# A change to a kernel

A Trainium2 kernel in Tile. Each change is traced through the code before it is run; then its result is given, and at the end why.

## The inputs

From the reference program:

~~~python
D_MODEL = 1024
BATCH = 1
SEQ = 512
DEPTH = 2
DEC_BATCH = 8
DEC_SEQ = 1
PAST_LEN = 2048
PAGE_SIZE = 128
N_META = 16
N_A_LAYERS = DEPTH // 2
N_B_LAYERS = DEPTH - N_A_LAYERS
SSM_EXPAND = 2
D_INNER = SSM_EXPAND * D_MODEL
SSM_HEAD_DIM = 64
SSM_HEADS = D_INNER // SSM_HEAD_DIM
SSM_GROUPS = 4
SSM_HEADS_PER_GROUP = SSM_HEADS // SSM_GROUPS
SSM_STATE = 128
D_CONV = 4
CONV_DIM = D_INNER + 2 * SSM_GROUPS * SSM_STATE
IN_PROJ_DIM = 2 * D_INNER + 2 * SSM_GROUPS * SSM_STATE + SSM_HEADS
SSD_CHUNK = 128
DIFF_HEADS = 8
DIFF_QK_DIM = 64
DIFF_V_DIM = 2 * DIFF_QK_DIM
ROT_DIM = DIFF_QK_DIM // 4
ROPE_THETA = 500000.0
Q_BLOCK = 128
D_FF = ((8 * D_MODEL + 3 * 256 - 1) // (3 * 256)) * 256
DEEPNORM_ALPHA = (2 * DEPTH) ** 0.25
DEEPNORM_BETA = (8 * DEPTH) ** -0.25
NORM_EPS = 1e-5
kernel_name = "yoco_mamba2_diffattn_decoder_step"
~~~

The reference program's inputs, by name, type and shape:

~~~text
x_prompt: float32 [1, 512, 1024]
x_sample: float32 [8, 1, 1024]
cache_k: float32 [160, 128, 8, 2, 64]
cache_v: float32 [160, 128, 8, 128]
state_ssm: float32 [1, 8, 32, 64, 128]
state_conv: float32 [1, 8, 3, 3072]
page_table: int32 [8, 16]
meta_tokens: float32 [16, 1024]
a_w_in: float32 [1, 1024, 5152]
a_conv_w: float32 [1, 4, 3072]
a_conv_b: float32 [1, 3072]
a_dt_bias: float32 [1, 32]
a_A_log: float32 [1, 32]
a_D: float32 [1, 32]
a_norm_w: float32 [1, 2048]
a_w_out: float32 [1, 2048, 1024]
kv_w_k: float32 [1024, 1024]
kv_w_v: float32 [1024, 1024]
b_w_q: float32 [1, 1024, 1024]
b_lambda: float32 [1, 4, 64]
b_subln_w: float32 [1, 128]
b_w_o: float32 [1, 1024, 1024]
ffn_w_gate: float32 [2, 1024, 2816]
ffn_w_up: float32 [2, 1024, 2816]
ffn_w_down: float32 [2, 2816, 1024]
ln_mix_w: float32 [2, 1024]
ln_mix_b: float32 [2, 1024]
ln_ffn_w: float32 [2, 1024]
ln_ffn_b: float32 [2, 1024]
~~~

## The kernel

This version passes the check below. Parts that the changes do not touch are left out, as marked.

~~~python
import heapq
import math
from contextlib import ExitStack
import numpy as np
import concourse.bass as bass
import concourse.tile as tile
from concourse import mybir
F32 = mybir.dt.float32
F32R = mybir.dt.float32r
BF16 = mybir.dt.bfloat16
I32 = mybir.dt.int32
AF = mybir.ActivationFunctionType
ALU = mybir.AluOpType
AX = mybir.AxisListType.X
PSUM = bass.MemoryType.PSUM
DRAM = bass.MemoryType.DRAM
P = 128
T = 536
NPR = 528
NB = 8
HM = ((0, 268), (268, 268))
FW, FH = ((16, 512),), ((16, 256), (272, 256))
HL = ((16, 260), (276, 260))
HK = ((0, 272), (272, 264))
HQ = ((16, 256), (272, 264))
ALPHA = 4.0 ** 0.25
EPS = 1e-5
LNW = 268
NE = 24
MSP = 15
ES0 = 24
KACT = (6, 7)
AHEAD = {'ln': 200, 'head': 0, 'ssd_group': 300, 'dec_softmax': 0, 'decode': 300, 'conv': 0, 'dec_ssm': -100}
QP, QL = 1.5, 1.0
SWAP = list(range(8, 16)) + list(range(8)) + list(range(16, 32))
Y = (3.0, 4.5, 1.5, 0.2, 2.0)
XBC = [m for g in range(4) for m in (32 + g, 36 + g, *range(16 + 4 * g, 20 + 4 * g))]
LAM0 = 0.8 - 0.6 * math.exp(-0.3)
CH = ((0, 16), (16, 128), (144, 128), (272, 128), (400, 128))
def bc(ap, axis, n):
    a = [list(x) for x in ap.ap]
    a.insert(axis, [0, n])
    return bass.AP(tensor=ap.tensor, offset=ap.offset, ap=a)
class Sched:
    def __init__(self):
        self.t = 0.0
        self.heap = []
        self.n = 0
        self.done = set()
        self.busy = False
    def spawn(self, gen, delay=0.0):
        self.n += 1
        heapq.heappush(self.heap, (self.t + delay, self.n, gen))
        return gen
# ... lines 55 to 70 left out
    def pump(self):
        if self.busy:
            return
        self.busy = True
        while self.heap and self.heap[0][0] <= self.t:
            self._step()
        self.busy = False
    def finish(self, gen):
        assert not self.busy
        self.busy = True
        while id(gen) not in self.done:
            self.t = max(self.t, self.heap[0][0])
            self._step()
        self.busy = False
class Kernel:
    def __init__(self, tc, ins, outs):
        self.tc, self.nc = tc, tc.nc
        self.i, self.o = ins, outs
        self.S = Sched()
        self.S.tc = tc
    def mmr(self, out, l, r, start, stop):
        self.S.t += max(r.free_size(), 256) / 2400.0
        return self.nc.tensor.matmul(out, lhsT=l, rhs=r, start=start, stop=stop)
    def mmf(self, out, l, r, start=True, stop=True, share=1):
        self.S.t += max(4 * r.free_size() / 2400.0, 0.21) / share
        return self.nc.tensor.matmul(out, lhsT=l, rhs=r, start=start, stop=stop)
    def tr(self, out, in_, n):
        self.S.t += 0.11
        return self.nc.tensor.transpose(out, in_, self.ident[:n, :n])
    def ps(self, tag):
        return self.pp.tile([P, 512], F32, tag=tag, name="ps_" + tag)
    def gps(self):
        t = self.ps("g%d" % (self.gi % self.gn))
        self.gi += 1
        return t
    def wplan(self):
        i = self.i
        q = []
        def add(name, m, k0, k1):
            q.append((name, m, k0, k1))
        add("w_dt", 0, 0, 8)
        for m in XBC + list(range(16)):
            add("w_in", m, 0, 8)
        def groups(*gs):
            for g in gs:
                for name, m, parts in g:
                    for k0, k1 in parts:
                        add(name, m, k0, k1)
# ... lines 119 to 140 left out
    def wensure(self, load, split):
        nc = self.nc
        while self.wload < min(load, len(self.wq)):
# ... lines 144 to 146 left out
            raw = self.wpool.tile([P, 8, P], F32, tag="raw", name="raw", bufs=3)
# ... lines 148 to 155 left out
        while self.wsplit < min(split, len(self.wq)):
            raw, n, mw = self.wt[self.wsplit]
            hi = self.wpool.tile([P, 8, P], F32R, tag="whi", name="whi", bufs=4)
            lo = self.wpool.tile([P, 8, P], F32R, tag="wlo", name="wlo", bufs=4)
# ... lines 160 to 165 left out
    def lo_engine(self):
        if self.phase == "attn":
            return self.nc.gpsimd
        return self.nc.vector
    def wget(self, n):
        i = self.wnext
        self.wnext += n
        self.wensure(i + n, i + n)
        out = [self.wt.pop(i + j) for j in range(n)]
        return out
    def wahead(self, n):
        self.wensure(self.wnext + max(n, 3), self.wnext + n)
    def unit(self, ps, chunks, xk, cols, m=P):
        c0, n = cols
        k = 0
        tot = sum(c[2] for c in chunks)
        for hi, lo, kc, mw in chunks:
            for j in range(kc):
# ... lines 184 to 186 left out
                self.mmr(ps[:m, :n], hi[:, j, :mw], xl, False, False)
                self.mmr(ps[:m, :n], lo[:, j, :mw], xh, False, k == tot - 1)
                k += 1
                if j % 2 == 1:
                    self.S.pump()
        self.S.pump()
    def split(self, hi, lo, x):
        self.nc.scalar.copy(hi, x)
        self.nc.vector.tensor_tensor(out=lo, in0=x, in1=hi.bitcast(F32), op=ALU.subtract)
    def ln_shift(self, m, tv, c0, n):
        V, A = self.nc.vector, self.nc.scalar
        kv = self.stat[0][:, c0:c0 + n]
        if m == 0:
            pk = self.ps(self.lnps[0])
            self.mmf(pk[:, :n], self.ones, tv)
            A.activation(kv, pk[:, :n], AF.Copy, scale=1.0 / P)
        V.tensor_tensor(out=tv, in0=tv, in1=kv, op=ALU.subtract)
    def ln_sum(self, m, tv, c0, n, fast, sq=None):
        V, A, G = self.nc.vector, self.nc.scalar, self.nc.gpsimd
        sv, qv = (x[:, c0:c0 + n] for x in self.stat[1:])
        E = V if fast else G
# ... lines 208 to 210 left out
        else:
            own = sq is not None
            sq = sq if own else self.scr(n)
            A.activation(sq, tv, AF.Square)
            (V if fast == 2 else G).tensor_tensor(out=sv, in0=sv, in1=tv, op=ALU.add)
            (V if own else E).tensor_tensor(out=qv, in0=qv, in1=sq, op=ALU.add)
    def ln(self, t3, s2, q2, li, n, hilo=None, xf_out=None, after=None):
        nc = self.nc
        V, A, G = nc.vector, nc.scalar, nc.gpsimd
# ... lines 220 to 223 left out
        md = self.sp.tile([P, 260], F32, tag="ln_md", name="ln_md")[:, :n]
        rs = self.sp.tile([P, 260], F32, tag="ln_rs", name="ln_rs")[:, :n]
        mdi = A.activation(md, pm[:, :n], AF.Copy, scale=1.0 / 1024)
        A.activation(rs, pm[:, :n], AF.Square, scale=1.0 / 1024)
        V.scalar_tensor_tensor(out=rs, in0=pv[:, :n], scalar=1.0 / 1024, in1=rs, op0=ALU.mult, op1=ALU.subtract)
        V.tensor_scalar(out=rs, in0=rs, scalar1=0.0, scalar2=None, op0=ALU.max)
        self.rsqrt(rs, rs, 1.0, mdi)
        for k in range(8):
            if k % 2 == 0:
                t2 = t3[:, k:k + 2, :]
                (G if k >= 4 and n > NE and not self.tight(li) else V).tensor_tensor(
                    out=t2, in0=t2, in1=bc(md, 1, 2), op=ALU.subtract)
                V.tensor_tensor(out=t2, in0=t2, in1=bc(rs, 1, 2), op=ALU.mult)
            w, b = self.lnw[:, li, k:k + 1], self.lnb[:, li, k:k + 1]
            if hilo is not None:
                hi, lo = hilo(k)
                A.activation(hi, t3[:, k, :], AF.Identity, bias=b, scale=w)
            if xf_out is not None:
                xf = xf_out(k)
            else:
                xf = self.sp.tile([P, LNW], F32, tag="lx", name="ln_xf", bufs=2)[:, :n]
            if (hilo is None and k % 2 == 0) or (self.tight(li) and k in KACT):
                A.activation(xf, t3[:, k, :], AF.Identity, bias=b, scale=w)
            else:
                E1 = V if self.tight(li) else G
                E1.tensor_scalar(out=xf, in0=t3[:, k, :], scalar1=w, scalar2=b, op0=ALU.mult, op1=ALU.add)
            if hilo is not None:
                (V if k % 2 == 0 or self.tight(li) else G).tensor_tensor(out=lo, in0=xf, in1=hi.bitcast(F32), op=ALU.subtract)
            if after is not None:
                after(k, xf)
    def lnp(self, t, li, c0, n, **kw):
        return self.ln(t[:, :, c0:c0 + n], self.stat[1][:, c0:c0 + n], self.stat[2][:, c0:c0 + n], li, n, **kw)
    def tight(self, li):
        return li in (1,)
    def rsqrt(self, out, in_, scale, after=None):
        A = self.nc.scalar
        p = out.partition_size()
        l = A.activation(out, in_, AF.Ln, bias=self.eps[:p, :], scale=scale)
        e = A.activation(out, out, AF.Exp, scale=-0.5)
        if after is not None:
            self.lastexp = e
            t = A.preload_act_table_set("natural_log_exp_and_others")
            self.order(after, t)
            self.order(t, l)
    def order(self, first, then):
        self.tc.add_manual_dep(then.ins, first.ins.name,
                               mybir.DependencyInfo(mybir.DependencyClass.NoSync, mybir.DependencyReason.DATA),
                               reason="order")
    def build(self):
        nc, tc = self.nc, self.tc
        with ExitStack() as ctx:
            self.cp = ctx.enter_context(tc.tile_pool(name="const", bufs=1))
            self.wpool = ctx.enter_context(tc.tile_pool(name="wts", bufs=1))
            self.rp = ctx.enter_context(tc.tile_pool(name="regions", bufs=1))
            self.dp = ctx.enter_context(tc.tile_pool(name="scratch", bufs=1, space=DRAM))
            self.pp = ctx.enter_context(tc.tile_pool(name="psum", bufs=1, space=PSUM))
# ... lines 280 to 286 left out
            with tc.tile_pool(name="mixer", bufs=1, side="right") as mp:
                self.mp = mp
                self.mixer()
            with tc.tile_pool(name="rest", bufs=1, side="right") as sp:
                self.sp = sp
                self.rest()
    def region(self, tag, shape, dt, name):
        if tag == "dA":
            return self.sp.tile(shape, dt, tag=tag, name=name)
        return self.rp.tile(shape, dt, tag=tag, name=name)
    def four(self, tag, dt, name):
        a = self.region(tag, [P, 3, T], dt, name)
        return [a[:, j, :] for j in range(3)] + [self.region(tag + "x", [P, T], dt, name + "x")]
    def scr(self, n):
        self.wi += 1
        return self.region(("R4ax", "R4bx")[self.wi % 2], [P, T], F32, "sgw")[:, :n]
    def consts(self):
        nc, i = self.nc, self.i
        cp = self.cp
        def load(name, shape, dt=F32):
            t = cp.tile(shape, dt, name="c_" + name, tag="c_" + name)
            self.later.append((t, i[name]))
            return t
        self.later = []
        self.ident = load("ident", [P, P])
        self.ones = cp.tile([P, P], F32, name="ones", tag="ones")
        nc.gpsimd.memset(self.ones, 1.0)
        self.eps = cp.tile([P, 1], F32, name="eps", tag="eps")
# ... lines 315 to 317 left out
    def mixer(self):
        nc, S, i, mp = self.nc, self.S, self.i, self.mp
        V, A, G = nc.vector, nc.scalar, nc.gpsimd
# ... lines 321 to 331 left out
        def load(name, shape, tag=None):
            t = mp.tile(shape, F32, name="m_" + name, tag=tag or "m_" + name)
            nc.sync.dma_start(out=t, in_=i[name])
            return t
# ... lines 336 to 338 left out
        cst = mp.tile([P, 24, 3, 8], F32, name="cst", tag="raw", bufs=2)
# ... lines 340 to 345 left out
        self.cpre = mp.tile([P, 24, 8], F32, name="cpre", tag="cpre")
        tmp = mp.tile([P, 24, 8], F32, name="ctmp", tag="dt_r")
# ... lines 348 to 351 left out
        self.cv = mp.tile([P, 24, 11], F32, name="cv", tag="cv")
        xk = lambda k: (self.xhi[:, k, :], self.xlo[:, k, :])
        ch = self.wget(1)
        self.dtT = mp.tile([32, T], F32, name="dtT", tag="t1", bufs=1)
        self.wahead(2)
        for c0, n in HM:
            ps = self.gps()
            self.unit(ps, ch, xk, (c0, n), m=32)
            A.copy(self.dtT[:, c0:c0 + n], ps[:32, :n])
        self.Bx = self.four("R4a", F32, "Bx")
        self.Cx = self.four("R4b", F32, "Cx")
        self.xs = [self.region("R2", [P, 8, T], F32, "xs0"), self.region("R3", [P, 8, T], F32, "xs1")]
        self.szE = self.region("R6", [P, 8, T], F32, "szE")
        self.sq = self.cp.tile([P, T], F32, name="sumsq", tag="sumsq")
        self.szs = mp.tile([P, 16, 8], F32, name="szs", tag="szs")
        dtg = S.spawn(self.dt_stage(dtb, alb), 1.5)
        ssd, dec = [], []
        for m in XBC:
            ch = self.wget(1)
            self.wahead(2)
            ci = m - 16
            raw = mp.tile([P, T + 3], F32, tag="raw", name="raw", bufs=2)
            G.memset(raw[:, 0:3], 0.0)
            dst = (self.Bx if ci < 20 else self.Cx)[ci % 4] if ci >= 16 else self.xs[ci // 8][:, ci % 8, :]
            for c0, n in HM:
                ps = self.gps()
                self.unit(ps, ch, xk, (c0, n))
                A.copy(raw[:, 3 + c0:3 + c0 + n], ps[:, :n])
                A.activation(dst[:, c0:c0 + n], ps[:, :n], AF.Identity, bias=self.cb[:, ci:ci + 1],
                             scale=self.cw[:, ci, 3:4])
            A.copy(self.cv[:, ci, :], ps[:, 257:268])
            S.spawn(self.conv(ci, raw, dst), 0.3)
            if ci < 16 and ci % 4 == 3:
                S.finish(dtg)
                prev = ssd[-1] if ssd else None
                ssd.append(self.ssd_group(ci // 4, prev))
                S.spawn(ssd[-1], 5.0)
                dec.append(self.dec_ssm(ci // 4, dec[-1] if dec else None))
                S.spawn(dec[-1], 7.0)
        yhi, ylo = {}, {}
        def part(k):
            return yhi[k // 4][k % 4] if k >= 8 else yhi[0][:, k, :], ylo[k // 8][:, k % 8, :]
        def split_y(k):
            y = self.xs[k // 8][:, k % 8, :]
            hi, lo = part(k)
            w = self.nw[:, k:k + 1]
            y, hi, lo = (x[:, 16:NPR] for x in (y, hi, lo))
            A.activation(hi, y, AF.Copy, scale=w)
            V.scalar_tensor_tensor(out=lo, in0=y, scalar=w, in1=hi.bitcast(F32), op0=ALU.mult, op1=ALU.subtract)
        for m in range(16):
# ... lines 402 to 417 left out
            for c0, n in HM:
                ps = self.gps()
                self.unit(ps, ch, xk, (c0, n))
                A.activation(self.szE[:, m % 4, c0:c0 + n], ps[:, :n], AF.Silu)
            if m < 12:
                G.tensor_scalar(out=self.szs[:, m, :], in0=self.szE[:, m % 4, NPR:], scalar1=1.0, scalar2=0.0,
# ... lines 424 to 427 left out
        st = mp.tile([P, 16, 8], F32, name="ssq", tag="dt_r")
# ... lines 429 to 438 left out
        self.y24 = self.cp.tile([P, 16, 32], F32, name="y24", tag="y24")
        G.memset(self.y24, 0.0)
        for r in range(2):
            b8 = slice(8 * r, 8 * r + 8)
            for d, c0, n in ((0, NPR, 8), (8, 0, 16)):
                V.tensor_tensor(out=self.y24[:, b8, d:d + n], in0=self.xs[r][:, :, c0:c0 + n],
# ... lines 445 to 450 left out
        for c0, n in HM:
            ps = self.ps("a")
            self.mmf(ps[:, :n], self.ones, self.sq[:, c0:c0 + n])
            self.rsqrt(self.rrms[:, c0:c0 + n], ps[:, :n], 1.0 / 2048)
    def conv(self, ci, raw, dst):
        V, A, G = self.nc.vector, self.nc.scalar, self.nc.gpsimd
        w = self.cw
        for k in (2, 1, 0):
            V.scalar_tensor_tensor(out=dst[:, :NPR], in0=raw[:, k:k + NPR], scalar=w[:, ci, k:k + 1],
                                   in1=dst[:, :NPR], op0=ALU.mult, op1=ALU.add)
        V.tensor_tensor(out=dst[:, NPR:], in0=dst[:, NPR:], in1=self.cpre[:, ci, :], op=ALU.add)
        yield 4.0
        A.activation(dst, dst, AF.Silu)
    def gate(self, k, n=NPR):
        V, A, G = self.nc.vector, self.nc.scalar, self.nc.gpsimd
        y = self.xs[k // 8][:, k % 8, :n]
        V.tensor_tensor(out=y, in0=y, in1=self.szE[:, k % 4, :n], op=ALU.mult)
        y = y[:, :NPR]
        if k == 0:
            A.activation(self.sq[:, :NPR], y, AF.Square)
        else:
            t = self.mp.tile([P, NPR], F32, tag="t1", name="gsq", bufs=1)
            A.activation(t, y, AF.Square)
            V.tensor_tensor(out=self.sq[:, :NPR], in0=self.sq[:, :NPR], in1=t, op=ALU.add)
    def dt_stage(self, dtb, alb):
        nc, mp = self.nc, self.mp
        V, A = nc.vector, nc.scalar
        pt = self.ps("a")
        self.tr(pt[:16, 0:32], self.dtT[:, 0:16], 32)
        for c in range(1, 5):
            self.tr(pt[:, 32 * c:32 * c + 32], self.dtT[:, CH[c][0]:CH[c][0] + P], 32)
        self.tr(pt[:8, 160:192], self.dtT[:, NPR:T], 32)
        small = lambda nm: mp.tile([P, 6, 32], F32, name=nm, tag="dt_" + nm)
# ... lines 484 to 487 left out
        V.tensor_tensor(out=x[:, 1:5, :], in0=pt[:, 32:160].rearrange("p (c h) -> p c h", h=32), in1=bc(dtb, 1, 4),
                        op=ALU.add)
        A.activation(alb, alb, AF.Exp)
        e, u, r = small("e"), small("u"), small("r")
        V.scalar_tensor_tensor(out=e, in0=x, scalar=-1.0, in1=x, op0=ALU.mult, op1=ALU.min)
        A.activation(e, e, AF.Exp)
        V.tensor_scalar(out=u, in0=e, scalar1=1.0, scalar2=None, op0=ALU.add)
        A.activation(dt, u, AF.Ln)
# ... lines 496 to 504 left out
        self.acs, self.dec = mp.tile([P, 5, 32], F32, name="acs", tag="dt_x"), mp.tile([P, 5, 32], F32, name="dec", tag="dt_e")
# ... lines 506 to 510 left out
        v3 = lambda ap: ap.rearrange("p (c h) -> p c h", h=32)
        A.copy(self.acs[:, 1:5, :], v3(pb[:, 32:160]))
        A.copy(self.acs[:16, 0, :], pb[:16, 0:32])
        A.activation(self.dec[:, 1:5, :], v3(pb[:, 288:416]), AF.Exp)
        A.activation(self.dec[:16, 0, :], pb[:16, 256:288], AF.Exp)
        V.tensor_tensor(out=self.dec[:, 1:5, :], in0=self.dec[:, 1:5, :], in1=self.dt[:, 1:5, :], op=ALU.mult)
        V.tensor_tensor(out=self.dec[:16, 0, :], in0=self.dec[:16, 0, :], in1=self.dt[:16, 0, :], op=ALU.mult)
        acsT = mp.tile([32, NPR], F32, name="acsT", tag="t1", bufs=1)
# ... lines 519 to 524 left out
        self.scr_acs = self.dp.tile([32, NPR], F32, name="scr_acs", tag="scr_acs")
        self.scr_chk = self.dp.tile([4, 8 * NPR], F32, name="scr_chk", tag="scr_chk")
        s = self.scr_chk
        for c0, n in CH:
            nc.sync.dma_start(out=bass.AP(tensor=s.tensor, offset=s.offset + 8 * c0,
                                          ap=[[8 * NPR, 4], [n, 8], [1, n]]), in_=acsT[:, c0:c0 + n])
        nc.sync.dma_start(out=self.scr_acs, in_=acsT)
        self.acsb = self.region("R5", [P, 8 * NPR], F32, "acsb")
        for c in range(5):
            self.load_acs(0, c)
# ... lines 535 to 537 left out
    def load_acs(self, g, c):
        c0, n = CH[c]
        s = self.scr_chk
        self.nc.sync.dma_start(out=self.acsb[:, 8 * c0:8 * c0 + 8 * n], in_=bass.AP(
            tensor=s.tensor, offset=s.offset + 8 * NPR * g + 8 * c0, ap=[[0, P], [1, 8 * n]]))
    def load_E(self, g):
        s = self.scr_acs
        for h2 in range(2):
            self.nc.sync.dma_start(out=self.Eg(g)[64 * h2:64 * h2 + 64], in_=bass.AP(
                tensor=s.tensor, offset=s.offset + (8 * g + h2) * NPR, ap=[[0, 64], [2 * NPR, 4], [1, NPR]]))
    def Eg(self, g):
        return self.szE[:, 0:4, :NPR] if g == 1 else self.szE[:, 4:8, :NPR]
    def ssd_group(self, g, prev):
        nc, mp = self.nc, self.mp
        V, A, G = nc.vector, nc.scalar, nc.gpsimd
        while prev is not None and id(prev) not in self.S.done:
            yield 1.0
        xs = lambda i: self.xs[g // 2][:, 4 * (g % 2) + i, :]
        B, C = self.Bx[g], self.Cx[g]
        if g in (1, 3):
            self.load_E(g + 1 if g == 1 else g)
        yield 3.0
        E = self.Eg(g)
        tot = mp.tile([P, 8, 5], F32, tag="tot", name="tot", bufs=2)
        Sp = None
        v8 = lambda ap: ap.rearrange("p (h d) -> p h d", d=64)
        for c, (c0, n) in enumerate(CH):
            hs = slice(8 * g, 8 * g + 8)
            pa, pb = self.ps("a"), self.ps("b")
            for i in range(4):
                self.tr(pa[:n, P * i:P * i + P], xs(i)[:, c0:c0 + n], P)
            self.tr(pb[:n, P:2 * P], B[:, c0:c0 + n], P)
            self.mmf(pb[:n, :n], B[:, c0:c0 + n], C[:, c0:c0 + n])
            Xdt = mp.tile([P, 512], F32, tag="Xdt", name="Xdt", bufs=1)
            Xde = mp.tile([P, 512], F32, tag="Xde", name="Xde", bufs=1)
            Bt = mp.tile([P, P], F32, tag="Bt", name="Bt", bufs=1)
            CBm = mp.tile([P, P], F32, tag="CBm", name="CBm", bufs=1)
            L = self.acsb[:, 8 * c0:8 * c0 + 8 * n].rearrange("p (h l) -> p h l", l=n)
            A.activation(tot[:, :, c], L[:, :, n - 1], AF.Exp)
            if c == 1:
                A.activation(E[:, :, 16:], E[:, :, 16:], AF.Exp)
            for h in range(8):
                A.activation(L[:n, h, :], L[:n, h, :], AF.Relu, scale=-1.0,
                             bias=self.acs[:n, c, 8 * g + h:8 * g + h + 1])
            A.activation(L[:n, :, :], L[:n, :, :], AF.Exp, scale=-1.0)
            A.copy(Bt[:n, :], pb[:n, P:2 * P])
            V.tensor_tensor(out=v8(Xdt[:n, :]), in0=v8(pa[:n, :]), in1=bc(self.dt[:n, c, hs], 2, 64), op=ALU.mult)
            V.tensor_tensor(out=CBm[:n, :n], in0=pb[:n, :n], in1=self.tri[:n, :n], op=ALU.mult)
            V.tensor_tensor(out=v8(Xde[:n, :]), in0=v8(pa[:n, :]), in1=bc(self.dec[:n, c, hs], 2, 64), op=ALU.mult)
            yield 2.0
            V.tensor_tensor(out=L[:n, :, :], in0=L[:n, :, :], in1=bc(CBm[:n, :n], 1, 8), op=ALU.mult)
            Sn = mp.tile([P, 512], F32, tag="S", name="S", bufs=2)
            if c > 0:
                V.tensor_tensor(out=v8(Sn), in0=v8(Sp), in1=bc(tot[:, :, c], 2, 64), op=ALU.mult)
            yield 2.0
            yd = self.ps("c").rearrange("p (i l) -> p i l", l=P)
# ... lines 594 to 612 left out
                self.load_acs(g + 1, c - 1)
            yield 1.0
        if g < 3:
            self.load_acs(g + 1, 4)
        for i in range(4):
            x = xs(i)[:, :NPR]
            V.scalar_tensor_tensor(out=x, in0=x, scalar=self.Dc[:, 4 * g + i:4 * g + i + 1], in1=E[:, i, :],
                                   op0=ALU.mult, op1=ALU.add)
        nc.sync.dma_start(out=self.o["ssm_p"][:, 512 * g:512 * g + 512], in_=Sp)
    def dec_ssm(self, g, prev):
        nc, mp, i = self.nc, self.mp, self.i
        V, A, G = nc.vector, nc.scalar, nc.gpsimd
        if g == 0:
            self.scr_rows = self.dp.tile([8, 2080], F32, name="scr_rows", tag="scr_rows")
            dAr = mp.tile([8, 32], F32, name="dAr", tag="dt_u")
            A.activation(dAr, self.a[:8, 5, :], AF.Exp)
            nc.gpsimd.dma_start(out=self.scr_rows[:, 2048:], in_=dAr)
        scr = self.scr_rows
        while prev is not None and id(prev) not in self.S.done:
            yield 1.0
        xs = self.xs[g // 2][:, 4 * (g % 2):4 * (g % 2) + 4, NPR:]
# ... lines 634 to 637 left out
        rows = mp.tile([8, 512], F32, name="rows", tag="dx", bufs=2)
        V.tensor_tensor(out=v8(rows), in0=v8(pa[:8, :]), in1=bc(self.dt[:8, 5, 8 * g:8 * g + 8], 2, 64), op=ALU.mult)
        nc.gpsimd.dma_start(out=scr[:, 512 * g:512 * g + 512], in_=rows)
        if g == 0:
            self.dA = mp.tile([P, 8, 32], F32, name="dA", tag="dA")
            nc.gpsimd.dma_start(out=self.dA, in_=bass.AP(tensor=scr.tensor, offset=scr.offset + 2048,
                                                         ap=[[0, P], [2080, 8], [1, 32]]))
        ysum = mp.tile([P, 512], F32, name="ysum", tag="ysum")
        yield 4.0
        for bq in range(2):
            sts = []
            for j in range(4):
                b = 4 * bq + j
                st = mp.tile([P, 512], F32, tag="st", name="st", bufs=5)
                dx = mp.tile([P, 512], F32, tag="dx", name="dx", bufs=2)
# ... lines 653 to 658 left out
                nc.gpsimd.dma_start(out=self.o["ssm_s"][b][:, 512 * g:512 * g + 512], in_=st)
                sts.append(st)
                yield 2.5
            pe = self.ps("e")
            last = None
            for j in (3, 0, 1, 2):
                mm = self.mmf(pe[32 * j:32 * j + 32, :], self.Cx[g][:, T - 32:T], sts[j], share=4)
                if last is not None:
                    self.order(last, mm)
                last = mm
            mk = self.rmask[:, bq:bq + 1]
            if bq == 0:
# ... lines 671 to 677 left out
        tmp = mp.tile([P, 4, 8], F32, name="ytmp", tag="ytmp")
# ... lines 679 to 683 left out
    def rest(self):
        nc, S, i, sp = self.nc, self.S, self.i, self.sp
        V, A, G = nc.vector, nc.scalar, nc.gpsimd
        self.stat = [sp.tile([P, T], F32, name="st" + x, tag="st" + x) for x in "ksq"]
        t = self.region("R6", [P, 8, T], F32, "t0")
        nc.sync.dma_start(out=t, in_=i["xT"])
        self.xs1 = sp.tile([P, 8, 32], F32, name="xs1", tag="xs1")
        G.memset(self.xs1, 0.0)
        def evac_out(m, ps, c0, n):
            tv = t[:, m, c0:c0 + n]
            p = ps[:, :n]
            V.tensor_tensor(out=p, in0=p, in1=self.rrms[:, c0:c0 + n], op=ALU.mult)
            V.scalar_tensor_tensor(out=tv, in0=tv, scalar=ALPHA, in1=p, op0=ALU.mult, op1=ALU.add)
            self.ln_shift(m, tv, c0, n)
            self.ln_sum(m, tv, c0, n, 2 * (m == 7), p)
        x1 = []
        def ln0(hf, c0, n):
            if hf == 0:
                x1.append(self.region("R2", [P, 8, T], F32R, "x1hi"))
                x1.append(self.region("R3", [P, 8, T], F32R, "x1lo"))
            return self.lnp(t, 0, c0, n, hilo=lambda k: tuple(x[:, k, c0:c0 + n] for x in x1))
        self.pt = sp.tile([1, P], I32, name="pt", tag="pt")
# ... lines 706 to 714 left out
        def lnps():
            self.lnps = "ab"
        def mk_x2():
            x2["h"] = self.region("R0", [P, 8, T], F32R, "x2hi")
            x2["l"] = self.region("R1", [P, 8, T], F32R, "x2lo")
        def lnf0(hf, c0, n):
            if hf == 0:
                mk_x2()
            return self.lnp(t2[0], 1, c0, n, hilo=lambda k: (x2["h"][:, k, c0:c0 + n], x2["l"][:, k, c0:c0 + n]))
        t2 = [None]
        def mk_t0():
            t2[0] = self.region("R6", [P, 8, T], F32, "t1")
            return t2[0]
# ... lines 728 to 734 left out
        def mk_t4():
            t4[0] = self.region("R0", [P, 8, T], F32, "t4")
            return t4[0]
        def lny(hf, c0, n):
            yf = self.region("R3" if hf == 0 else "R1", [P, 8, n], F32, "yf%d" % hf)
            def after(k, xf):
                if k % 2 == 1:
                    nc.sync.dma_start(out=self.o["y"][:, k - 1:k + 1, c0 - 16:c0 - 16 + n], in_=yf[:, k - 1:k + 1, :])
            return self.lnp(t4[0], 3, c0, n, xf_out=lambda k: yf[:, k, :], after=after)
# ... lines 744 to 746 left out
    def resid(self, tv, xh, xl, ps):
        V = self.nc.vector
        V.scalar_tensor_tensor(out=tv, in0=xh.bitcast(F32), scalar=ALPHA, in1=ps, op0=ALU.mult, op1=ALU.add)
        V.scalar_tensor_tensor(out=tv, in0=xl.bitcast(F32), scalar=ALPHA, in1=tv, op0=ALU.mult, op1=ALU.add)
    def proj(self, groups, xk, halves, evac, lnf, lasth=None):
        gens = []
        for gi, grp in enumerate(groups):
            last = gi == len(groups) - 1
            chs = [self.wget(nc_) for _, nc_ in grp]
            if not last:
                self.wahead(min(2, 4 - sum(n for _, n in grp)))
            for hf, (c0, n) in enumerate((lasth or halves) if last else halves):
                for (m, _), ch in zip(grp, chs):
                    ps = self.gps()
                    self.unit(ps, ch, xk, (c0, n))
                    evac(m, ps, c0, n)
                if last:
                    gens.append(self.S.spawn(lnf(hf, c0, n)) if lnf else None)
        self.wahead(2)
        return gens
    def ffn(self, xk, halves, mk_t, lnf, gens, after_first=None, lasth=None, regs=("R0", "R1")):
        nc, S, sp = self.nc, self.S, self.sp
        V, A = nc.vector, nc.scalar
        t = None
        for part in range(2):
# ... lines 772 to 777 left out
            while j < 11:
                first = part == 0 and j == 0 and gens is not None
                grp = [0, 1] if first else [j]
                chs = [self.wget(2) for _ in grp]
                if not first:
                    self.wahead(2)
                for hf, (c0, n) in enumerate((lasth or halves) if first else halves):
                    if first:
                        S.finish(gens[hf])
                        if hf == 1 and after_first is not None:
                            after_first()
                    for jj, (cg, cu) in zip(grp, chs):
                        pg, pu = self.gps(), None
                        self.unit(pg, [cg], xk, (c0, n))
                        sg = self.scr(n)
                        si = A.activation(sg, pg[:, :n], AF.Silu)
                        if self.lastexp is not None:
                            self.order(self.lastexp, si)
                            self.lastexp = None
                        pu = self.gps()
# ... lines 798 to 801 left out
                if first:
                    self.wahead(2)
                j += len(grp)
            if part == 0:
                t = mk_t()
            def evac(m, ps, c0, n):
                tv = t[:, m, c0:c0 + n]
                if part == 0:
                    xh, xl = xk(m)
                    self.resid(tv, xh[:, c0:c0 + n], xl[:, c0:c0 + n], ps[:, :n])
                    self.ln_shift(m, tv, c0, n)
                else:
                    V.tensor_tensor(out=tv, in0=tv, in1=ps[:, :n], op=ALU.add)
                    self.ln_sum(m, tv, c0, n, 2 * (m == 7))
# ... lines 816 to 820 left out
    def early_loads(self, t):
        nc, i, sp = self.nc, self.i, self.sp
        self.dd = sp.tile([P, 4, 1024], F32, name="dd", tag="dA")
# ... lines 824 to 827 left out
        for g in range(3):
            for w in ("w_gate0", "w_up0"):
                plan += [(w, 8 * g, min(8, 22 - 8 * g), k) for k in range(0, 8, 2)]
        plan += [("w_down0", 0, 8, k) for k in range(0, 22, 2)]
        plan += [("w_q", 0, 8, k) for k in range(0, 8, 2)]
        N = len(plan)
        self.eslots = [(r[0], d[0], r[1], d[1])[s % 4] if s < ES0 else d[s % 2] for s in range(N)]
        st = {"load": 0, "use": 0, "r5": False}
        def load(upto):
            while st["load"] < min(upto, N):
                s = st["load"]
                if s >= ES0 and not st["r5"] and s - st["use"] >= 2:
                    break
                w, m, nm, k = plan[s]
                nc.sync.dma_start(out=self.eslots[s][:, :nm, :],
                                  in_=i[w][m:m + nm][:, :, k:k + 2, :].rearrange("m p k c -> p m (k c)"))
                st["load"] += 1
        def get():
            load(st["use"] + (3 if st["use"] + 3 < ES0 or st["r5"] else 2))
            d = self.eslots[st["use"]]
            st["use"] += 1
            return d
        def r5():
            self.r5 = self.region("R5", [P, 4, 1024], F32, "r5")
            q = half(self.r5)
            st["r5"] = True
            s = st["load"]
            order = (q[0], d[0], d[1], q[1])
            for x in range(s, N):
                self.eslots[x] = order[(x - (N - 4)) % 4]
            self.kslot = [self.r5[:, 0, :], self.dd[:, 0, :], self.dd[:, 1, :]]
        self.early_r5 = r5
        load(4)
        return st, get
    def early(self, t):
        nc, S, i, sp = self.nc, self.S, self.i, self.sp
        V, A, G = nc.vector, nc.scalar, nc.gpsimd
        st, get = self.early_get
        def block8(nm, nk, xk, pace=3.2, after=None):
            ps = self.ps("a")
            for k0 in range(0, nk, 2):
                w = get()
                for k in range(2):
                    for j in range(nm // 2):
                        self.mmf(ps[32 * j:32 * j + 32, :256].rearrange("p (u c) -> p u c", c=P), xk(k0 + k),
                                 w[:, 2 * j:2 * j + 2, P * k:P * k + P], start=k0 + k == 0, stop=k0 + k == nk - 1,
                                 share=4)
                if after is not None:
                    after(k0)
                yield pace
            r = sp.tile([P, 256], F32, tag="d_ob", name="e_row", bufs=1)
            A.copy(r[:16 * nm, :], ps[:16 * nm, :256])
            st["row"] = r
        def tblock(nm):
            ps = self.ps("b")
            n = 16 * nm
            for u in range(2):
                self.tr(ps[:, P * u:P * u + n], st["row"][:n, P * u:P * u + P], n)
            return ps[:, :256].rearrange("p (u j b) -> p u j b", u=2, b=32)[:, :, :nm // 2, :]
        def norm(ts, li):
            ss = sp.tile([P, 2, NE], F32, name="ss", tag="idb")
            sq = sp.tile([P, 8, NE], F32, name="esq", tag="d_ob", bufs=1)
            pk = self.ps("c")
            self.mmf(pk[:, :NE], self.ones, ts[:, 0, :])
            A.activation(ss[:, 0, :], pk[:, :NE], AF.Copy, scale=1.0 / P)
            V.tensor_tensor(out=ts, in0=ts, in1=bc(ss[:, 0, :], 1, 8), op=ALU.subtract)
            A.activation(sq, ts, AF.Square)
            V.reduce_sum(ss[:, 0, :], ts.rearrange("p k b -> p b k"), axis=AX)
            V.reduce_sum(ss[:, 1, :], sq.rearrange("p k b -> p b k"), axis=AX)
            yield from self.ln(ts, ss[:, 0, :], ss[:, 1, :], li, NE, xf_out=lambda k: self.xs1[:, k, :NE])
        ts = sp.tile([P, 8, NE], F32, name="ts0", tag="hE")
# ... lines 899 to 901 left out
        for d, c0, n in ((0, NPR, 8), (8, 0, 16)):
# ... lines 903 to 909 left out
        hE = sp.tile([P, 22, 32], F32, name="hE", tag="hE")
        x1 = lambda k: self.xs1[:, k, :]
        for g in range(3):
            nm = min(8, 22 - 8 * g)
            yield from block8(nm, 8, x1)
            yield 0.8
            sg = sp.tile([P, 256], F32, tag="e_sg", name="e_sg")
# ... lines 917 to 923 left out
        ts = sp.tile([P, 8, NE], F32, name="ts", tag="hE")
# ... lines 925 to 933 left out
        qr = sp.tile([P, 256], F32, name="qr", tag="hE")
        rot = sp.tile([P, 2, 8], F32, name="rot", tag="e_rot")
        s = i["rot_s"]
        nc.gpsimd.dma_start(out=rot, in_=bass.AP(tensor=s.tensor, offset=s.offset, ap=[[0, P], [8, 2], [1, 8]]))
        def pages(k0):
            if k0 == 2:
                for n in range(2):
                    self.page("cache_k", n, self.kslot[n % 3])
# ... lines 942 to 945 left out
        tm = sp.tile([P, 4, 4, 8], F32, name="tm", tag="e_sg")
# ... lines 947 to 953 left out
        self.scr_q = self.dp.tile([8, 1024], F32, name="scr_q", tag="scr_q")
# ... lines 955 to 960 left out
    def page(self, cache, n, slot):
        nc = self.nc
        rv = nc.sync.value_load(self.pt[0:1, n:n + 1], min_val=0, max_val=159)
        nc.sync.dma_start(out=slot, in_=self.i[cache][bass.ds(rv, 1), :, :].rearrange("o p f -> (o p) f"))
    def decode(self):
        nc, S, i, sp = self.nc, self.S, self.i, self.sp
        V, A, G = nc.vector, nc.scalar, nc.gpsimd
# ... lines 968 to 970 left out
        self.Mb = sp.tile([P, 8, 16], F32, name="Mb", tag="Mb")
        self.Sb = sp.tile([P, 8, 16], F32, name="Sb", tag="Sb")
        self.oT = sp.tile([P, 8, 16], F32, name="oT", tag="oT")
        kq, vq = {}, {}
        N = 128
        def qload(b):
            q = self.scr_q
            nc.sync.dma_start(out=qslot[b % 2], in_=bass.AP(tensor=q.tensor, offset=q.offset + 1024 * b,
                                                            ap=[[0, P], [1, 1024]]))
        page = self.page
        VL = 24
# ... lines 982 to 984 left out
        for n in range(N + VL + 1):
            if n < N:
# ... lines 987 to 989 left out
                if p == 0:
                    sc = sp.tile([P, 288], F32, tag="sc", name="sc", bufs=3)
# ... lines 992 to 1015 left out
    def dec_softmax(self, b, sc):
        nc, sp = self.nc, self.sp
        V, A = nc.vector, nc.scalar
        s3 = sc[:, :256].rearrange("p (g c) -> p g c", c=16)
        mx = sp.tile([P, 16], F32, tag="d_mx", name="d_mx")
# ... lines 1021 to 1024 left out
        m1 = sp.tile([16, 1], F32, tag="d_m1", name="d_m1")
        dg = sp.tile([16, 16], F32, tag="d_dg", name="d_dg")
# ... lines 1027 to 1038 left out
    def dec_out(self, b, pe):
        sp = self.sp
        V, A = self.nc.vector, self.nc.scalar
        ob = sp.tile([P, 256], F32, tag="d_ob", name="d_ob", bufs=1)
        A.copy(ob, pe[:, :256])
        yield 1.0
        pc = self.ps("c")
        for r in range(2):
            self.tr(pc[:, P * r:P * r + P], ob[:, P * r:P * r + P], P)
        src = bass.AP(tensor=pc.tensor, offset=pc.offset, ap=[list(pc.ap[0]), [36, 4], [130, 2], [1, 2]])
        V.tensor_copy(self.oT[:, b, :].rearrange("p (j r c) -> p j r c", r=2, c=2), src)
    def attention(self, x2, gens):
        nc, S, i, sp = self.nc, self.S, self.i, self.sp
        V, A, G = nc.vector, nc.scalar, nc.gpsimd
# ... lines 1053 to 1067 left out
        self.vf = [self.cp.tile([P, T], F32, name="vf", tag="sumsq"), b4[2][:, :]]
# ... lines 1069 to 1073 left out
        self.qsm = sp.tile([P, 8, 8], F32, name="qsm", tag="qsm")
        self.ksm = sp.tile([P, 8, 8], F32, name="ksm", tag="ksm")
        self.vsm = sp.tile([P, 8, 8], F32, name="vsm", tag="vsm")
        self.oF = self.region("R3", [P, 8, T], F32, "oF")
        self.ohi = None
        lv = sp.tile([P, 4, 64], F32, name="lv", tag="d_ob", bufs=1)
        s = i["b_lambda"]
        nc.sync.dma_start(out=lv, in_=bass.AP(tensor=s.tensor, offset=s.offset, ap=[[0, P], [64, 4], [1, 64]]))
        l2 = sp.tile([P, 2], F32, name="l2", tag="l2")
# ... lines 1083 to 1085 left out
        self.nlam = sp.tile([P, 1], F32, name="nlam", tag="nlam")
        V.tensor_tensor(out=self.nlam, in0=l2[:, 1:2], in1=l2[:, 0:1], op=ALU.subtract)
        V.tensor_scalar(out=self.nlam, in0=self.nlam, scalar1=-LAM0, scalar2=None, op0=ALU.add)
        self.subw = sp.tile([P, 1], F32, name="subw", tag="subw")
        nc.sync.dma_start(out=self.subw, in_=i["subln_w"])
        V.tensor_scalar(out=self.subw, in0=self.subw, scalar1=1.0 - LAM0, scalar2=None, op0=ALU.mult)
        nz = sp.tile([P, P], F32, name="nz", tag="e_row", bufs=2)
        V.memset(nz, 0.0)
        kz = sp.tile([P, 2, 2, 2, 16], F32R, name="kz", tag="e_sg")
        A.copy(kz.rearrange("p s a b c -> p (s a b c)"), nz)
        self.kz = [kz[:, x] for x in range(2)]
        self.idb = sp.tile([P, P], BF16, name="idb", tag="idb")
        self.neg = sp.tile([P, P], BF16, name="neg", tag="neg")
        nt = sp.tile([P, P], F32, name="nt", tag="e_row", bufs=2)
# ... lines 1100 to 1105 left out
        def kvq(h, wi, ch, hf):
            c0, n = (HK if wi < 2 else HQ)[hf]
            ps = self.gps()
            self.unit(ps, ch, x2k, (c0, n))
            A.copy((self.kf, self.vf, self.qf)[wi][h % 2][:, c0:c0 + n], ps[:, :n])
# ... lines 1111 to 1131 left out
    def out_norm(self, x2, x3):
        nc, S = self.nc, self.S
        V, A = nc.vector, nc.scalar
# ... lines 1135 to 1162 left out
        for hf, (c0, n) in enumerate(HL):
# ... lines 1164 to 1175 left out
    def rotate(self, x, halves):
        V = self.nc.vector
        for c0, n in halves:
            x_ = x[:, c0:c0 + n]
            tm = self.sp.tile([P, LNW], F32, tag="lx", name="rot", bufs=2)[:, :n]
            V.stream_shuffle(tm, x_, SWAP)
            V.tensor_tensor(out=x_, in0=x_, in1=self.cos[:, c0:c0 + n], op=ALU.mult)
            V.tensor_tensor(out=tm, in0=tm, in1=self.sin[:, c0:c0 + n], op=ALU.mult)
            V.tensor_tensor(out=x_, in0=x_, in1=tm, op=ALU.add)
    def xps(self):
        t = self.ps(("c", "d", "g2")[self.xi % 3])
        self.xi += 1
        return t
    def head(self, h):
        nc, S, i, sp = self.nc, self.S, self.i, self.sp
        V, A, G = nc.vector, nc.scalar, nc.gpsimd
# ... lines 1192 to 1218 left out
        ss = sp.tile([P, 4], F32, tag="a_ss", name="a_ss", bufs=2)
        s0 = sp.tile([P, 4], F32, tag="a_s0", name="a_s0", bufs=2)
        ob = self.stat[1 + s2]
        def maps(b):
# ... lines 1223 to 1239 left out
            m = sp.tile([P, 4], F32, tag="a_m", name="a_m", bufs=2)
            sm = sp.tile([P, 5], F32, tag="a_s", name="a_s", bufs=2)
# ... lines 1242 to 1271 left out
        def values(b):
# ... lines 1273 to 1288 left out
            jk = sp.tile([P, P], F32, tag="e_row", name="jk", bufs=2)
# ... lines 1290 to 1303 left out
        rs = sp.tile([P, 4], F32, tag="a_rs", name="a_rs", bufs=2)
        V.tensor_tensor(out=ss, in0=ss, in1=s0, op=ALU.add)
        A.activation(rs, ss, AF.Ln, scale=1.0 / 128)
        A.activation(rs, rs, AF.Exp, scale=-0.5)
# ... lines 1308 to 1320 left out
    def split_w(self, hi, lo, x):
        self.nc.scalar.activation(hi, x, AF.Copy, scale=self.subw)
        self.nc.vector.scalar_tensor_tensor(out=lo, in0=x, scalar=self.subw, in1=hi.bitcast(F32), op0=ALU.mult,
                                            op1=ALU.subtract)
    def dec_final(self):
        nc, sp = self.nc, self.sp
        V, A = nc.vector, nc.scalar
        while self.nheads < 8:
            yield 0.5
        fin = sp.tile([P, 5, 8, 16], F32, name="fin", tag="hE")
# ... lines 1331 to 1335 left out
        blk = sp.tile([P, 256], F32, name="blk", tag="d_ob", bufs=1)
# ... lines 1337 to 1344 left out
        A.activation(eM, eM, AF.Exp, scale=0.125)
        A.activation(eN, eN, AF.Exp, scale=0.125)
# ... lines 1347 to 1368 left out
def pack(w):
    k, m = w.shape
    return np.ascontiguousarray(w.reshape(k // P, P, m // P, P).transpose(2, 1, 0, 3))
def cols(v):
    return np.ascontiguousarray(v.reshape(-1, P).T)
# ... lines 1374 to 1417 left out
    co, si = np.cos(ang).astype(f), np.sin(ang).astype(f)
# ... lines 1419 to 1430 left out
OUTS = {"y": (P, 8, 520), "k": (8, P, T), "v": (8, P, T), "ssm_p": (P, 2048), "conv_p": (P, 24, 3),
        "ssm_s": (8, P, 2048), "conv_s": (P, 24, 3, 8)}
def trace(nc, arrays):
    ins = {k: nc.dram_tensor("in_" + k, v.shape, mybir.dt.from_np(v.dtype), kind="ExternalInput").ap()
           for k, v in arrays.items()}
    outs = {k: nc.dram_tensor("out_" + k, s, F32, kind="ExternalOutput").ap() for k, s in OUTS.items()}
    with tile.TileContext(nc, schedule_with_timeline_sim=True) as tc:
        with tc.manual_schedule(engines={mybir.EngineType.SP}):
            Kernel(tc, ins, outs).build()
    return {"in_" + k: v for k, v in arrays.items()}
def unpack(r):
    g = {k: np.asarray(r["out_" + k]) for k in OUTS}
    y = g["y"].transpose(2, 1, 0).reshape(520, 1024)
    kT = g["k"].transpose(2, 0, 1).reshape(T, 8, 2, 64)
    vT = g["v"].transpose(2, 0, 1).reshape(T, 8, P)
    cs = g["conv_s"].transpose(3, 2, 1, 0).reshape(8, 3, 3072)
    cp = g["conv_p"].transpose(2, 1, 0).reshape(3, 3072)
    c = np.ascontiguousarray
    return (c(y[:512][None]), c(y[512:][:, None]), c(kT[:NPR][None]), c(vT[:NPR][None]),
            c(g["ssm_p"].T.reshape(1, 1, 32, 64, P)), c(cp[None, None]),
            c(kT[NPR:][:, None]), c(vT[NPR:][:, None]),
            c(g["ssm_s"].transpose(0, 2, 1).reshape(1, 8, 32, 64, P)), c(cs[None]))
def kernel(**inputs):
    import concourse.bacc as bacc
    from concourse.bass_utils import run_bass_kernel_spmd as run
    arrays = layout(inputs)
    nc = bacc.Bacc("TRN2", target_bir_lowering=False, num_devices=1)
    named = trace(nc, arrays)
    r = run(nc, [named], core_ids=[0])
    return unpack(r.results[0])
~~~

## The check

Each version is built for the chip and then run in the instruction-level simulator with its race detector on. The run must end, and the outputs must be finite and agree with the reference within bounds. A version can fail by a data race, a semaphore race, a deadlock, NaN or inf, wrong values, a read of memory that it has not written, or a refusal by the build. The simulator fills memory that was never written with NaN and refuses most reads of bytes that still belong to an earlier tile. Tile gives a tile its slot at its first write; tiles of one tag take their slots in the order in which the code first writes them, while other ready work may be reordered; a deadlock over slots is found when the kernel is built.

## Change 1, to the kernel above

~~~diff
--- before.py
+++ after.py
@@ -366,6 +366,7 @@
         self.szs = mp.tile([P, 16, 8], F32, name="szs", tag="szs")
         dtg = S.spawn(self.dt_stage(dtb, alb), 1.5)
         ssd, dec = [], []
+        self.pair = []
         for m in XBC:
             ch = self.wget(1)
             self.wahead(2)
@@ -459,8 +460,17 @@
             V.scalar_tensor_tensor(out=dst[:, :NPR], in0=raw[:, k:k + NPR], scalar=w[:, ci, k:k + 1],
                                    in1=dst[:, :NPR], op0=ALU.mult, op1=ALU.add)
         V.tensor_tensor(out=dst[:, NPR:], in0=dst[:, NPR:], in1=self.cpre[:, ci, :], op=ALU.add)
-        yield 4.0
-        A.activation(dst, dst, AF.Silu)
+        self.pair.append(dst)
+        if len(self.pair) < 2:
+            return
+        two, self.pair = self.pair, []
+        yield 3.0
+        last = None
+        for d in two:
+            si = A.activation(d, d, AF.Silu)
+            if last is not None:
+                self.order(last, si)
+            last = si
     def gate(self, k, n=NPR):
         V, A, G = self.nc.vector, self.nc.scalar, self.nc.gpsimd
         y = self.xs[k // 8][:, k % 8, :n]
@@ -561,8 +571,15 @@
         tot = mp.tile([P, 8, 5], F32, tag="tot", name="tot", bufs=2)
         Sp = None
         v8 = lambda ap: ap.rearrange("p (h d) -> p h d", d=64)
+        hs = slice(8 * g, 8 * g + 8)
+        def Lc(c):
+            c0, n = CH[c]
+            return self.acsb[:, 8 * c0:8 * c0 + 8 * n].rearrange("p (h l) -> p h l", l=n)
+        def relus(c):
+            L, n = Lc(c), CH[c][1]
+            sub = [(L[:n, h, :], self.acs[:n, c, 8 * g + h:8 * g + h + 1]) for h in range(8)]
+            return [(L[:n, :, :], L[:n, :, :], -1.0, sub)]
         for c, (c0, n) in enumerate(CH):
-            hs = slice(8 * g, 8 * g + 8)
             pa, pb = self.ps("a"), self.ps("b")
             for i in range(4):
                 self.tr(pa[:n, P * i:P * i + P], xs(i)[:, c0:c0 + n], P)
@@ -572,14 +589,13 @@
             Xde = mp.tile([P, 512], F32, tag="Xde", name="Xde", bufs=1)
             Bt = mp.tile([P, P], F32, tag="Bt", name="Bt", bufs=1)
             CBm = mp.tile([P, P], F32, tag="CBm", name="CBm", bufs=1)
-            L = self.acsb[:, 8 * c0:8 * c0 + 8 * n].rearrange("p (h l) -> p h l", l=n)
-            A.activation(tot[:, :, c], L[:, :, n - 1], AF.Exp)
-            if c == 1:
-                A.activation(E[:, :, 16:], E[:, :, 16:], AF.Exp)
-            for h in range(8):
-                A.activation(L[:n, h, :], L[:n, h, :], AF.Relu, scale=-1.0,
-                             bias=self.acs[:n, c, 8 * g + h:8 * g + h + 1])
-            A.activation(L[:n, :, :], L[:n, :, :], AF.Exp, scale=-1.0)
+            L = Lc(c)
+            if c == 0:
+                ex = [(tot[:, :, x], Lc(x)[:, :, CH[x][1] - 1], 1.0) for x in range(5)]
+                self.exps(ex + [(E[:, :, 16:], E[:, :, 16:], 1.0)])
+                self.exps(relus(0) + relus(1))
+            elif c in (2, 4):
+                self.exps([e for x in range(c, min(c + 2, 5)) for e in relus(x)])
             A.copy(Bt[:n, :], pb[:n, P:2 * P])
             V.tensor_tensor(out=v8(Xdt[:n, :]), in0=v8(pa[:n, :]), in1=bc(self.dt[:n, c, hs], 2, 64), op=ALU.mult)
             V.tensor_tensor(out=CBm[:n, :n], in0=pb[:n, :n], in1=self.tri[:n, :n], op=ALU.mult)
@@ -619,6 +635,17 @@
             V.scalar_tensor_tensor(out=x, in0=x, scalar=self.Dc[:, 4 * g + i:4 * g + i + 1], in1=E[:, i, :],
                                    op0=ALU.mult, op1=ALU.add)
         nc.sync.dma_start(out=self.o["ssm_p"][:, 512 * g:512 * g + 512], in_=Sp)
+    def exps(self, todo):
+        A = self.nc.scalar
+        for e in todo:
+            for x, b in (e[3] if len(e) > 3 else ()):
+                A.activation(x, x, AF.Relu, scale=-1.0, bias=b)
+        last = None
+        for e in todo:
+            x = A.activation(e[0], e[1], AF.Exp, scale=e[2])
+            if last is not None:
+                self.order(last, x)
+            last = x
     def dec_ssm(self, g, prev):
         nc, mp, i = self.nc, self.mp, self.i
         V, A, G = nc.vector, nc.scalar, nc.gpsimd
~~~

### Trace

**1. Hunks, in order.**
- Mixer: `self.pair = []`, a Python list; no memory.
- The first of a pair returns; the second yields 3.0 and traces two Silu with an order edge between them.
- `ssd_group`: `hs` is hoisted; helpers `Lc` and `relus` index `acsb` (R5, [128, 4224]) and `acs` [128, 5, 32]; `tot` (tag "tot", bufs=2) is filled completely at c == 0; the Exp of `E` (R6) moves from c == 1 to c == 0; Relu/Exp of chunks run at c = 0, 2, 4.
- New `exps`: Relus first, then Exps chained by `order`.
- No PSUM bank, pool tag, shape or explicit semaphore is new.

**2. Does every `dst` get its Silu?** XBC yields, per g, m = 32+g, 36+g, 16+4g..19+4g, so ci = 16+g, 20+g, 4g, 4g+1, 4g+2, 4g+3. For g = 0 the pairs are (16,20), (0,1), (2,3); for g = 2, (18,22), (8,9), (10,11); for g = 3, (19,23), (12,13), (14,15). There are 24 entries and 12 pairs, with nothing left in the list. The generators enter the heap at `self.t + 0.3` with rising `self.n`, so they start in spawn order. `two, self.pair = self.pair, []` runs before the yield, so a third conv starting during the wait goes into a fresh list. The body contains `yield`, so `return` simply ends the generator. `_step` is left out.

**3. Can a reader of `xs`, `Bx` or `Cx` be traced before the Silu?** Tile orders accesses as traced, so an early read would take the unactivated value. The last pair of a group closes with ci = 4g+3, spawned with delay 0.3, and the Silu comes 3.0 later, about 3.3 plus pump lateness. `unit` pumps every two j, about six matmuls of 268/2400 = 0.11, so the lateness from `unit` itself is below 1. `ssd_group` is spawned after it at 5.0 and yields 3.0 again before its first transpose, about 8.0. `dec_ssm` starts at 7.0. For g = 0, the conv is already in the heap at `S.finish(dtg)`, and the group is spawned after the finish. The older member of a pair waits only for the next conv, still ahead of the group. Before the change the Silu stood at about 4.3, so the second member now comes earlier. The margin holds.

**4. Is the conv arithmetic complete before the Silu?** For the first `dst` the three `scalar_tensor_tensor` calls and the add of `cpre` are traced before `append`. The Silu on ScalarE then reads `dst`, a tracked dependency on VectorE. `raw` is read only before the yield, so its two slots are held no longer than before.

**5. Are all five chunks present when `tot` is filled at c == 0?** `ex` reads `Lc(x)[:, :, CH[x][1] - 1]` for x = 0..4. For g = 0, `dt_stage` runs `for c in range(5): self.load_acs(0, c)`, and `S.finish(dtg)` completes its tracing before the group is spawned. For g = 1, group 0 issues `self.load_acs(g + 1, c - 1)` inside its loop (its guard is left out) and `self.load_acs(g + 1, 4)` after it. Group 1 starts only when `id(prev)` is in `done`. With c = 1..4 giving chunks 0..3, all five loads precede the reads. Bytes: chunk 4 occupies columns 3200 to 4224, chunk 1 columns 128 to 1152; they are disjoint.

**6. Is a chunk rewritten before its last column reaches `tot`?** The Relu writes `L` in place, so a late `tot` read would take a damaged column. `self.exps(ex + ...)` is traced wholly before `self.exps(relus(0) + relus(1))`; chunks 2, 3 and 4 are altered later still. The in-place write after the read is a tracked same-engine hazard. It closes.

**7. Is each chunk activated exactly once and before use?**
- c = 0: chunks 0 (n = 16) and 1 (n = 128); Exp then Relu cannot swap, since `exps` traces all Relus first and each Exp reads its Relus' output.
- c = 1: neither branch; `L = Lc(1)` is ready.
- c = 2: `range(2, 4)` gives 2 and 3.
- c = 3: none; chunk 3 is ready.
- c = 4: `range(4, 5)` gives 4.

The bias `self.acs[:n, c, 8 * g + h:8 * g + h + 1]` is evaluated inside `relus(c)` with that chunk's c and n, so chunk 1 uses row 1, not row 0. Scale is -1.0 in both operations, as before.

**8. Can a refill for g+1 strike a chunk activated early?** At trip c the refill covers chunk c-1. Chunk 1, activated at c = 0, is consumed at c = 1 and refilled at c = 2. Chunk 3, activated at c = 2, is consumed at c = 3 and refilled at c = 4. No activated chunk is refilled before its own trip.

**9. Does the earlier Exp of `E` meet its load or a write?** For g = 1, `load_E(2)` goes to `szE[:, 4:8]`, while group 1 works in `szE[:, 0:4]`. For g = 3, `load_E(3)` is traced before `yield 3.0`, hence before the Exp. `dt_stage`'s E loads lie among left-out lines, but dt is finished before either version touches `E`. The Exp covers columns 16 to 528; chunk 0 is columns 0 to 16. The c = 0 consumer is left out; its chunk bounds do not meet the moved range, and no printed write intervenes.

**10. Are the operands legal?** `tot[:, :, x]` is [128, 8] with step 5 in fp32, as before. Partitions come from dim 0. `E[:, :, 16:]` is unchanged. Everything is SBUF to SBUF on ScalarE.

**11. Do the NoSync edges hide a needed wait or form a cycle?** The Silu pair writes different slices; the Exp outputs are different `tot` columns, different chunks, or `E`. No chained pair carries data. All edges lie on ScalarE, which the Trainium skill (PSUM page) describes as a strict FIFO queue. Each edge runs from an earlier traced instruction to a later one.

**12. Could the earlier waits deadlock over slots or the SP queue?** The first `exps` of group g+1 now needs `load_acs(g+1, 4)`, which waits for group g's chunk 4, traced earlier. No access moves past the first write of the next tile of its tag: `acsb`, `szE`, `xs`, `Bx` and `Cx` live through all four groups, and `tot` keeps two slots with one allocation per group. Dependencies still point backwards in traced order, SP's included.

**13. Do the moved names resolve?** `hs`, `Lc` and `relus` are set before the loop; comprehension variables stay local; `len(e) > 3` selects only Relu entries; `exps` is a method, and `activation` already returns an object that `order` accepts (`si`, `mdi`).

**14. Weighing.** No fault followed. The riskiest new access is the c == 0 read of chunks 1 to 4 of `acsb`. It is closed by `self.load_acs(g + 1, 4)` together with the wait on `prev`, and by tracing the `tot` Exps ahead of every Relu. Remaining doubt lies in left-out lines. The forecast is a pass.

Verdict before the run: it passes the check (chance of passing: 88 in 100).

### Result

The version passed the check.

## Why change 1 passed

A near version produced NaN or inf:

~~~text
NonfiniteError: dt.float32@acsb_392_set+255:[[4224, 128], [128, 8]]_acted has 52 nonfinite elements, 5.078125%
~~~

From that version to this one:

~~~diff
--- before.py
+++ after.py
@@ -593,5 +593,6 @@
             if c == 0:
                 ex = [(tot[:, :, x], Lc(x)[:, :, CH[x][1] - 1], 1.0) for x in range(5)]
-                self.exps(ex + relus(0) + relus(1) + [(E[:, :, 16:], E[:, :, 16:], 1.0)])
+                self.exps(ex + [(E[:, :, 16:], E[:, :, 16:], 1.0)])
+                self.exps(relus(0) + relus(1))
             elif c in (2, 4):
                 self.exps([e for x in range(c, min(c + 2, 5)) for e in relus(x)])
~~~

The pass turns on the trace order of the `tot` reads and the in-place Relu on the same `acsb` chunk. `exps` runs two loops: first every `A.activation(x, x, AF.Relu, scale=-1.0, bias=b)` of the whole list, then every Exp in list order. The `tot` entries must read the raw last column of each chunk, so no Relu of that chunk may share their list. `self.exps(ex + [(E[:, :, 16:], E[:, :, 16:], 1.0)])` comes first and holds no Relu entries; `self.exps(relus(0) + relus(1))` follows.

The near version put both in one list. Although `ex` stood first, the Relus of chunks 0 and 1 were traced before it. The message names the operand: offset 255 = 128 + 127 is chunk 1's last column, over 128 partitions and 8 heads with step 128. By then it held relu(acs − acsb), zero or positive, and the Exp with scale 1.0 overflowed in 52 of 1024 elements, 5.078125%. Chunk 0's column was altered on 16 partitions too; the message reports no nonfinite value there.

Tile keeps a read and a write of the same bytes in traced order, so the traced order must be the intended one. Before change 1, the `tot` Exp also stood ahead of the Relu loop in each trip.

The trace in hindsight. Step 6 decided it: the `tot` Exps are "traced wholly before" the Relu call, and step 14 ranks this access as the riskiest. The recounted numbers agree: 12 conv pairs, chunk 1 at columns 128 to 1152, chunk 4 at 3200 to 4224. Step 3's "about six matmuls" rests partly on the left-out lines of `unit`, and the spawn timing on the left-out part of `_step`; step 5's refill guard and step 9's E loads for group 0 and 1 are also left out. For the simulator, the pass settles that the Silu timing, refills and builder's slot order hold in this build; it settles nothing about the chip.

To carry over. When a helper regroups in-place operations by kind, trace the helper's loops rather than the list's order, and check that no entry still needing the raw bytes shares a call with an entry whose earlier phase overwrites them.
